# A change to a kernel

A Trainium2 kernel in raw Bass. Each change is traced through the code before it is run; then its result is given, and at the end why.

## The inputs

From the reference program:

~~~python
D_MODEL = 1024
BATCH = 1
SEQ = 512
DEPTH = 2
HEAD_DIM = 64
N_HEADS_A = 6
DILATED_PATTERNS = ((128, 1), (512, 4), (2048, 16))
N_HEADS_B = 6
Q_LORA_RANK = 384
KV_LORA_RANK = 256
QK_NOPE_DIM = 64
QK_ROPE_DIM = 32
V_HEAD_DIM = 64
ROPE_BASE = 10000.0
MLA_Q_BLOCK = 128
N_HEADS_C = 4
GRID_W = 64
NA_ROWS = 8
NA_COLS = 16
NA_COL_BLOCK = 16
NA_COL_SPAN = 32
WIDTH_A = N_HEADS_A * HEAD_DIM
WIDTH_B = N_HEADS_B * V_HEAD_DIM
WIDTH_C = N_HEADS_C * HEAD_DIM
MIX_WIDTH = WIDTH_A + WIDTH_B + WIDTH_C
SPLIT_SIZES = (WIDTH_A, WIDTH_A, WIDTH_A, Q_LORA_RANK, KV_LORA_RANK, QK_ROPE_DIM, WIDTH_C, WIDTH_C, WIDTH_C)
IN_COLS = sum(SPLIT_SIZES)
D_FF = 2816
N_EXPERTS = 8
TOP_K = 2
D_FF_EXPERT = 3584
MOE_BLOCK = 128
RMS_EPS = 1e-6
NEG_INF = -1e30
kernel_name = "hybrid_dilated_mla_neighbourhood_moe_encoder"
_drawn_inputs = setup_inputs
def setup_inputs(seed: int = 0) -> dict:
    key = jax.random.key(seed)
    ks = jax.random.split(key, 24)
    f32 = jnp.float32
    n_dense = (DEPTH + 1) // 2
    n_moe = DEPTH // 2
    res = (2 * DEPTH) ** -0.5
    def normal(k, shape, fan_in, gain=1.0):
        return jax.random.normal(k, shape, f32) * (gain * fan_in ** -0.5)
    def norm_gain(k, shape):
        return 1.0 + 0.02 * jax.random.normal(k, shape, f32)
    return {
        "x": jax.random.normal(ks[0], (BATCH, SEQ, D_MODEL), f32),
        "g_mix": norm_gain(ks[1], (DEPTH, D_MODEL)),
        "w_in": normal(ks[2], (DEPTH, D_MODEL, IN_COLS), D_MODEL),
        "g_q": norm_gain(ks[3], (DEPTH, Q_LORA_RANK)),
        "g_kv": norm_gain(ks[4], (DEPTH, KV_LORA_RANK)),
        "w_uq": normal(ks[5], (DEPTH, Q_LORA_RANK, N_HEADS_B * (QK_NOPE_DIM + QK_ROPE_DIM)), Q_LORA_RANK),
        "w_ukv": normal(ks[6], (DEPTH, KV_LORA_RANK, N_HEADS_B * (QK_NOPE_DIM + V_HEAD_DIM)), KV_LORA_RANK),
        "rpb": 0.1 * jax.random.normal(ks[7], (DEPTH, N_HEADS_C, 2 * NA_ROWS - 1, 2 * NA_COLS - 1), f32),
        "g_out_a": norm_gain(ks[8], (DEPTH, WIDTH_A)),
        "g_out_b": norm_gain(ks[9], (DEPTH, WIDTH_B)),
        "g_out_c": norm_gain(ks[10], (DEPTH, WIDTH_C)),
        "w_o": normal(ks[11], (DEPTH, MIX_WIDTH, D_MODEL), MIX_WIDTH, res),
        "g_ffn": norm_gain(ks[12], (DEPTH, D_MODEL)),
        "w1": normal(ks[13], (n_dense, D_MODEL, D_FF), D_MODEL),
        "w3": normal(ks[14], (n_dense, D_MODEL, D_FF), D_MODEL),
        "w2": normal(ks[15], (n_dense, D_FF, D_MODEL), D_FF, res),
        "w_router": normal(ks[16], (n_moe, D_MODEL, N_EXPERTS), D_MODEL),
        "e_w1": normal(ks[17], (n_moe, N_EXPERTS, D_MODEL, D_FF_EXPERT), D_MODEL),
        "e_w3": normal(ks[18], (n_moe, N_EXPERTS, D_MODEL, D_FF_EXPERT), D_MODEL),
        "e_w2": normal(ks[19], (n_moe, N_EXPERTS, D_FF_EXPERT, D_MODEL), D_FF_EXPERT, res),
        "g_final": norm_gain(ks[20], (D_MODEL,)),
    }
def setup_inputs(seed=0):
    import zlib
    import numpy as np
    out = dict(_drawn_inputs(seed))
    spreads = {}
    factors = {'g_q': 5.59,
     'g_kv': 3.313,
     'g_out_a': 4.992,
     'g_out_b': 4.04,
     'g_out_c': 5.026,
     'g_ffn': 3.173,
     'g_final': 2.965}
    for name, (base, spread) in spreads.items():
        noise = np.random.default_rng([zlib.crc32(name.encode()), seed]).standard_normal(out[name].shape)
        drawn = base * np.exp(spread * noise) if base else spread * noise
        out[name] = __import__('jax').numpy.asarray(drawn.astype(out[name].dtype))
    for name, factor in factors.items():
        out[name] = (out[name] * factor).astype(out[name].dtype)
    return out
~~~

## The kernel

This version passes the check below. Parts that the changes do not touch are left out, as marked.

~~~python
from contextlib import ExitStack
import concourse.bass as bass
from concourse import mybir
F32 = mybir.dt.float32
F32R = mybir.dt.float32r
U32 = mybir.dt.uint32
I32 = mybir.dt.int32
ALU = mybir.AluOpType
ACT = mybir.ActivationFunctionType
AX = mybir.AxisListType
P = 128
SEQ, D, LAYERS = 512, 1024, 2
NT = SEQ // P
ND = D // P
HD = 64
HA, HB, HC = 6, 6, 4
NH = HA + HB + HC
RQ, RKV, ROPE = 384, 256, 32
QKB = HD + ROPE
WA, WB, WC = HA * HD, HB * HD, HC * HD
IN_COLS = 3 * WA + RQ + RKV + ROPE + 3 * WC
COL_QA, COL_KA, COL_VA = 0, WA, 2 * WA
COL_B = 3 * WA
COL_QC = COL_B + RQ + RKV + ROPE
COL_KC, COL_VC = COL_QC + WC, COL_QC + 2 * WC
DB = RQ + RKV + ROPE
DFF = 2816
NE, DFE = 8, 3584
GRID, NAR, NAC = 64, 8, 16
EPS = 1e-6
NEG = -1e30
STRIP = 2 * SEQ - P
UNIT = 2 * P
NU = (2 * SEQ) // UNIT + NE - 1
PADW = 128
RING = 6144
T_ID = 0
T_EPS = T_ID + P
T_COS = T_EPS + 1
T_SIN = T_COS + NT * HB * 16
T_DIST = T_SIN + NT * HB * 16
T_AMASK = T_DIST + STRIP
T_CMASK = T_AMASK + STRIP
T_TRI = T_CMASK + GRID
T_ONES = T_TRI + P
T_UNIT = T_ONES + P
T_E = T_UNIT + NU * NE
T_W = T_E + NE
PAIRS = [("A", 0), ("A", 1), ("A", 2), ("B", 0), ("B", 1), ("B", 2), ("C", 0), ("C", 1)]
STEPS = NH * NT
FT = DFF // P
FE = DFE // P
ARENA = 25472
ROWS = 2 * D
FC = 4
CHUNKS = FE // FC
SLOTS = 7
SLOT = ND * FC * P
PARTS = 3 * CHUNKS
EHS = 4
GIVEN_GU, GIVEN_FREE, GIVEN_Y, GIVEN_TURN = FE, 4, 4, 2
Y_TURNS = {2: (0, 1), 4: (2, 3)}
CLASSES = [128, 132, 136, 140, 144, 148, 152, 156, 160, 168, 176, 184, 192, 208, 224, 256]
HIGH = -(1 << 12)
WS = 3
VS = 3
GROUPS = [(0, WA), (WA, WA + WB), (WA + WB, D)]
CH = DFF // UNIT
SLOPES = [2.0 ** (-8.0 * (h + 1) / HA) for h in range(HA)]
QSCALE = {"A": HD ** -0.5, "B": QKB ** -0.5, "C": HD ** -0.5}
ROT = 6
def front_jobs():
    j = []
    for t in range(NT + 1):
        j += [(("hT", t, i), "AD"[i]) for i in range(2)] if t < NT else []
        j += [(("cb", t - 1, i), "AD"[i]) for i in range(2)] if t else []
    j += [(("v", t, i), "AD"[i]) for t in range(NT) for i in range(2)]
    j += [(("cT", t, i), "AD"[i]) for t in range(NT) for i in range(2)]
    j += [(("qn", t, i), "A") for t in range(NT) for i in range(2)]
    j += [(("kvn", t, i), "D") for t in range(NT) for i in range(2)]
    j += prep_jobs(0)
    j += [(("S", 0), "D"), (("S", 1), "D")]
    for g in range(STEPS):
        if g + 2 < STEPS:
            j.append((("S", g + 2), "X" if PAIRS[(g + 2) // 8][0] == "B" else "D"))
        j.append((("PT", g), "AD"[g % 2]))
        p, k = g // 8, g % 8
        if p + 1 < len(PAIRS):
            j += prep_at(p + 1, k)
    for t in range(NT + 1):
        j += [(("yT", t, i), "AD"[i]) for i in range(2)] if t < NT else []
        j += [(("op", t - 1, 0), "D")] if t else []
    return j
def second_norm_jobs(l):
    j = []
    for t in range(NT + 2):
        j += [(("op", t, 1), "D")] if t < NT else []
        j += [(("h2", t - 1, i), "AD"[i]) for i in range(2)] if 1 <= t <= NT else []
        j += [(("lg", t - 2), "D")] if t >= 2 and l == LAYERS - 1 else []
    return j
def prep_jobs(p):
    if PAIRS[p][0] == "B":
        return [(("qk", p, w, i), "D") for i in range(2) for w in range(2)]
    return [(("qk", p, w), "D") for w in range(2)]
def prep_at(p, k):
    js = prep_jobs(p)
    at = [1, 2, 3, 4] if len(js) == 4 else [1, 3]
    return [js[at.index(k)]] if k in at else []
def dense_jobs():
    j = [((m, f), "AD"[m == "u"]) for f in range(FT) for m in ("g", "u")]
    j += [(("d", i, t), "D") for i in range(2) for t in range(NT)]
    return j
def moe_front_jobs():
    return [(("lt",), "D"), (("rk",), "D")]
def split_order():
    order = [("w", 0), ("w", 1), ("x", 0), ("w", 2), ("x", 1), ("x", 2), ("x", 3)]
    order += [("w", j) for j in range(WS, 2 * FT)] + [("h", 0), ("v", 0), ("v", 1)]
    for f in range(1, FT):
        order += [("h", f), ("v", f + 1)]
    return order + [("v", n) for n in range(FT + 1, 2 * FT)]
SPLITS = split_order()
def split_of(kind, j):
    return SPLITS.index((kind, j))
class Jobs:
    def __init__(self):
        self.at, self.who, self.nth, self.count = {}, [], [], {"A": 0, "D": 0, "X": 0}
        self.exps = 0
        for l in range(LAYERS):
            for name, who in front_jobs() + second_norm_jobs(l) + (dense_jobs() if l == 0 else moe_front_jobs()):
                self.at[(l,) + name] = len(self.who)
                self.who.append(who)
                if who == "X":
                    self.nth.append(l * STEPS + name[1] + 1)
                else:
                    self.count[who] += 1
                    self.nth.append(self.count[who])
        self.n = len(self.who)
    def bank(self, *name):
        return self.at[name] % ROT
    def filled(self, *name):
        return self.at[name] + 1
    def emptied(self, *name):
        return self.nth[self.at[name]]
def trunk(nc, a):
    J = Jobs()
    ctx = ExitStack()
    with ctx:
        def sb(name, cols, dt=F32, rows=P):
            return ctx.enter_context(nc.sbuf_tensor(name, [rows, cols], dt))
        def sem(name):
            return ctx.enter_context(nc.semaphore(name))
        ps = ctx.enter_context(nc.psum_tensor("ps", [P, 8, 512], F32))
# ... lines 153 to 163 left out
        def part(n):
            s = off[0]
            off[0] += n
            assert off[0] <= ARENA, off[0]
            return A0[:, s:s + n]
# ... lines 169 to 193 left out
        pt = soft[:, 3 * SEQ:5 * SEQ].rearrange("p (b s) -> p b s", b=2)
# ... lines 195 to 211 left out
        xh3, xl3 = (v[:, :].rearrange("p (k s) -> p k s", k=ND) for v in (x_high, x_low))
        h_high = nc.alloc_sbuf_tensor_at("h_high", [P, FT * SEQ], F32R, offset=A0_at)
        h_low0 = nc.alloc_sbuf_tensor_at("h_low_0", [P, SEQ], F32R, offset=A0_at + 4 * (FT + 26) * SEQ)
        hh3 = h_high[:, :].rearrange("p (f s) -> p f s", f=FT)
# ... lines 216 to 218 left out
        v_parts = [w_parts[:, o:o + 2 * SEQ].rearrange("p (j c) -> p j c", j=2) for o in (4 * D, 5 * D, 3 * D)]
        w5 = w_parts[:, :].rearrange("p (b j k c) -> p b j k c", b=WS, j=2, k=ND)
        at = (FT + 22) * SEQ
        high = A0[:, at:at + 2 * D].rearrange("p (b k c) -> p b k c", b=2, k=ND)
# ... lines 223 to 247 left out
        XT = hT[:, 0:ND * UNIT].rearrange("p (k s) -> p k s", k=ND)
        back = A0[:, 0:8 * D].rearrange("p (n d) -> p n d", n=2 * NT)
        used = [0]
        def rt(*shape):
            n = 1
            for d in shape:
                n *= d
            v = gains[:, 2 * D + used[0]:2 * D + used[0] + n]
            used[0] += n
            return v.rearrange("p (a b) -> p a b", a=shape[0]) if len(shape) == 2 else v
        logit, top, lot0, lot1, both = (rt(NT, NE) for _ in range(5))
# ... lines 259 to 265 left out
        planf = rt(3 * NU + 2)
        hot_at = rt(NT)
        plan = rt(3 * NU + 2).bitcast(I32)
        slot = rt(NT * 2).bitcast(U32)
        wr = rt(ND * NE).rearrange("p (k e) -> p k e", k=ND)
        rows_dram = nc.dram_tensor("rows_by_slot", [(NU + 2) * UNIT, D], F32).ap()
        y_dram = nc.dram_tensor("results_by_slot", [(NU + 1) * UNIT, D], F32).ap()
        pad_dram = nc.dram_tensor("padded_bias", [GRID, LAYERS * HC * 15, PADW], F32).ap()
        loaded = [sem("ring_loaded_0"), sem("ring_loaded_1")]
        tab_in, gains_in = sem("tables_loaded"), sem("gains_loaded")
        x_in = [sem(f"x_loaded_{t}") for t in range(NT)]
        ident_in, mix_in = sem("identity_loaded"), sem("first_gain_loaded")
        act_link = sem("act_order")
        rpb_in, pad_set, pad_out = sem("position_bias_loaded"), sem("pad_set"), sem("pad_stored")
        filled = sem("banks_filled")
        heads_high = sem("high_parts_of_heads_made")
        emptied = {"A": sem("banks_emptied_by_act"), "D": sem("banks_emptied_by_dve"), "X": sem("exponentials_done")}
        sq_done, rms_ready = sem("square_sums_done"), sem("rms_ready")
        h_ready = sem("normed_rows_ready")
        lat_ready = sem("latents_normed")
        rope_ready = sem("rope_done")
        nmax_ready = sem("row_maxima_ready")
        pv_done = sem("head_steps_accumulated")
        o_out = sem("head_outputs_stored")
        strip_ready, strip_in, strip_half = sem("strips_ready"), sem("strips_loaded"), sem("strip_half_built")
        y_ready = sem("group_rows_ready")
        gains_free = sem("gains_free")
        dve_link = sem("dve_order")
        out_done = sem("output_stored")
        masked, low_made, high_made = sem("bits_masked"), sem("low_parts_made"), sem("high_parts_made")
        fin_ready, sums_ready = sem("final_rows_ready"), sem("final_sums_ready")
        filled_before, router_in = sem("rows_filled_before_scatter"), sem("router_loaded")
# ... lines 298 to 308 left out
        def wsrc(ap, c0, n):
            return ap[:, c0:c0 + n].rearrange("(k p) c -> p k c", p=P)
        def entry(key, loads, last):
            entries.append((key, loads, last))
        for l in range(LAYERS):
            w_in, w_uq, w_ukv, w_o = (a[n][l] for n in ("w_in", "w_uq", "w_ukv", "w_o"))
# ... lines 315 to 323 left out
            if l == 0:
                w1, w3, w2 = a["w1"][0], a["w3"][0], a["w2"][0]
                for c in range(CH):
                    entry((l, "f", c), [(0, 8, UNIT, wsrc(w1, UNIT * c, UNIT)),
                                        (8 * UNIT, 8, UNIT, wsrc(w3, UNIT * c, UNIT))], ("split", "w", 4 * c + 3))
                for i in range(2):
                    for c in range(2):
                        entry((l, "w2", i, c),
                              [(0, FT // 2, 512, w2[c * DFF // 2:(c + 1) * DFF // 2, 512 * i:512 * i + 512]
                                .rearrange("(k p) c -> p k c", p=P))],
                              ("split", "v", i * FT + (c + 1) * FT // 2 - 1))
        n_of = {e[0]: n for n, e in enumerate(entries)}
        loads_to = [0, 0]
        full_at = []
        for n, e in enumerate(entries):
            loads_to[n % 2] += 16 * len(e[1])
            full_at.append(loads_to[n % 2])
        def wview(key, i=0):
            n = n_of[key]
            o, k, c, _ = entries[n][1][i]
            s = (n % 2) * RING + o
            return ring[:, s:s + k * c].rearrange("p (k c) -> p k c", k=k)
        def layer_gains(l):
            return [(g_mix, a["g_mix"][l]), (g_ffn, a["g_ffn"][l]),
                    (g_out[:, 0:WA], a["g_out_a"][l]), (g_out[:, WA:WA + WB], a["g_out_b"][l]),
                    (g_out[:, WA + WB:], a["g_out_c"][l]), (g_q, a["g_q"][l]), (g_kv, a["g_kv"][l])]
        NG = 7
        block = ctx.enter_context(nc.Block())
        def parts_free(engine, kind, j):
            if kind == "w" and j >= WS:
                engine.wait_ge(filled, J.filled(0, "gu"[(j - WS) % 2], (j - WS) // 2))
            elif kind == "v" and j < VS:
                engine.wait_ge(filled, J.filled(0, "u", FT - 2 if j < 2 else FT - 1))
            elif kind == "v" and j - VS == FT - 1:
                engine.wait_ge(filled, J.filled(0, "d", 0, NT - 1))
            elif kind == "v":
                engine.wait_ge(w2_used, j - VS + 1 - (j - VS >= FT))
        @block.sync
        def _(sp):
            sp.dma_start(x3[:, 0, :], a["x"][0, 0:P, :]).then_inc(x_in[0], 16)
            sp.dma_start(tab[:, 0:T_COS], a["tables"][:, 0:T_COS]).then_inc(ident_in, 16)
            sp.dma_start(g_mix, a["g_mix"][0].partition_broadcast(P)).then_inc(mix_in, 16)
            sp.dma_start(x3[:, 1, :], a["x"][0, P:2 * P, :]).then_inc(x_in[1], 16)
            for n, (key, loads, last) in enumerate(entries):
                if n >= 2:
                    last_use = entries[n - 2][2]
                    if last_use[0] == "split":
                        sp.wait_ge(low_made, split_of(*last_use[1:]) + 1)
                    else:
                        sp.wait_ge(filled, J.filled(*last_use))
                for (o, k, c, src) in loads:
                    s = (n % 2) * RING + o
                    sp.dma_start(ring[:, s:s + k * c].rearrange("p (k c) -> p k c", k=k), src)\
                        .then_inc(loaded[n % 2], 16)
                if n == 0:
                    for t in range(2, NT):
                        sp.dma_start(x3[:, t, :], a["x"][0, t * P:(t + 1) * P, :]).then_inc(x_in[t], 16)
                    sp.dma_start(tab[:, T_COS:], a["tables"][:, T_COS:]).then_inc(tab_in, 16)
            L = LAYERS - 1
            def load_part(e, p):
                c, m = divmod(p, 3)
                if m < 2:
                    src = a[("e_w1", "e_w3")[m]][0][e][:, c * FC * P:(c + 1) * FC * P].rearrange("(k p) c -> p k c", p=P)
                    sp.dma_start(gate_up[p % SLOTS], src).then_inc(slot_in[p % SLOTS], 16)
                else:
                    src = a["e_w2"][0][e][c * FC * P:(c + 1) * FC * P, :].rearrange("(f p) c -> p f c", p=P)
                    sp.dma_start(down[p % SLOTS], src).then_inc(slot_in[p % SLOTS], 16)
            def slot_used(u, p):
                c, m = divmod(p, 3)
                sp.wait_ge(dn_done if m == 2 else gu_filled, u * FE + (c * FC + FC + GIVEN_GU))
            sp.wait_ge(pv_done, LAYERS * STEPS)
            for p in range(SLOTS - 3):
                load_part(0, p)
# ... lines 397 to 423 left out
        def _(pool):
# ... lines 425 to 429 left out
            for dst, src in layer_gains(0)[1:]:
                pool.dma_start(dst, src.partition_broadcast(P)).then_inc(gains_in, 16)
            pool.wait_ge(rpb_in, 16)
            pool.wait_ge(tab_in, 16)
# ... lines 434 to 437 left out
            for l in range(LAYERS):
                for n in range(HA + HC):
# ... lines 440 to 454 left out
                    else:
                        h = n - HA
                        for r in range(2):
# ... lines 458 to 460 left out
                            pool.dma_start(buf[r * GRID:(r + 1) * GRID, :]
                                           .rearrange("p (a c) -> p a c", a=14), src).then_inc(strip_in, 16)
                        pool.wait_ge(strip_in, 32 * (l * HC + h + 1))
                        b3 = buf.rearrange("p (a c) -> p a c", a=14)
                        cm = tab[:, T_CMASK:T_CMASK + GRID].unsqueeze(1).to_broadcast([P, 14, GRID])
                        nc.gpsimd.tensor_tensor(b3, b3, cm, ALU.add).then_inc(strip_ready, 1)
                if l == 0:
# ... lines 468 to 470 left out
                    for dst, src in layer_gains(1):
                        pool.dma_start(dst, src.partition_broadcast(P)).then_inc(gains_in, 16)
            pool.wait_ge(y_ready, LAYERS * NT)
            pool.dma_start(wr, a["w_router"][0].rearrange("(k p) e -> p k e", p=P)).then_inc(router_in, 16)
# ... lines 475 to 501 left out
        def _(pe):
            pe.wait_ge(ident_in, 16)
            def take(*name):
                n = J.at[name]
                if n >= ROT:
                    pe.wait_ge(emptied[J.who[n - ROT]], J.nth[n - ROT])
                return ps[:, n % ROT, :]
            def arrived(key):
                n = n_of[key]
                pe.wait_ge(loaded[n % 2], full_at[n])
            def emptied_upto(*name):
                pe.wait_ge(emptied[J.who[J.at[name]]], J.emptied(*name))
            def turn(job, srcs):
                b = take(*job)
                for i, s in enumerate(srcs):
                    w = s.shape[1]
                    last = nc.tensor.transpose(b[0:w, i * P:(i + 1) * P], s, ident)
                last.then_inc(filled, 1)
            def rows_times(job, lhsT, w, kt, t, c0, n):
                b = take(*job)
                for k in range(kt):
                    last = nc.tensor.matmul(b[:, 0:n], lhsT[:, k, t * P:(t + 1) * P], w[:, k, c0:c0 + n],
                                            start=(k == 0), stop=(k == kt - 1))
                last.then_inc(filled, 1)
            def cols_times(job, w, c0):
                b = take(*job)
                for k in range(ND):
                    last = nc.tensor.matmul(b[:, :], w[:, k, c0:c0 + P], hT3[:, k, :],
                                            start=(k == 0), stop=(k == ND - 1))
                last.then_inc(filled, 1)
            def parts_made(n):
                pe.wait_ge(low_made, n + 1)
                pe.wait_ge(high_made, n + 1)
            def norm_turn(l, name, t):
                rows = h4 if name == "h2" else mixed
                pe.wait_ge(h_ready, (2 * l + (name == "h2")) * NT + t + 1)
                for i in range(2):
                    turn((l, name, t, i), [rows[:, t, (4 * i + k) * P:(4 * i + k + 1) * P] for k in range(4)])
            def turned_rows_stored(l, name, t):
                emptied_upto(l, name, t, 0)
                emptied_upto(l, name, t, 1)
            def prep(l, name):
                p, w = name[1], name[2]
                kind, pp = PAIRS[p]
                if kind == "B":
                    h = 2 * pp + name[3]
                    src = kvn4 if w else qn4
                    turn((l,) + name, [src[:, t, h, 0:QKB] for t in range(NT)])
                    return
                key = (l, "qk" + kind)
                arrived(key)
                cols_times((l,) + name, wview(key), (WA if kind == "A" else WC) * w + P * pp)
            def logits(t):
                turned_rows_stored(LAYERS - 1, "h2", t)
                b = take(LAYERS - 1, "lg", t)
                for k in range(ND):
                    last = nc.tensor.matmul(b[0:NE, 0:P], wr[:, k, :], hT3[:, k, t * P:(t + 1) * P],
                                            start=(k == 0), stop=(k == ND - 1))
                last.then_inc(filled, 1)
            for l in range(LAYERS):
# ... lines 562 to 582 left out
                for t in range(NT):
                    for i in range(2):
                        rows_times((l, "qn", t, i), cT[:, 0:3, :], wview((l, "uq"), 0), 3, t, 3 * QKB * i, 3 * QKB)
                for t in range(NT):
                    for i in range(2):
                        rows_times((l, "kvn", t, i), cT[:, 3:5, :], wview((l, "uq"), 1), 2, t, 3 * P * i, 3 * P)
                for name, _ in prep_jobs(0):
                    prep(l, name)
                def scores(g):
                    h, t = divmod(g, NT)
                    p, i = divmod(h, 2)
                    kind = PAIRS[p][0]
                    if t == 0:
# ... lines 596 to 600 left out
                        q, k = qkh[0:QKB, p % 2, 0, i, at], qkh[0:QKB, p % 2, 1, i, :]
                        nc.tensor.matmul(b[:, :], q, kl4[0:QKB, p % 2, i, :], start=True, stop=False)
                        nc.tensor.matmul(b[:, :], ql4[0:QKB, p % 2, i, at], k, start=False, stop=False)
                        nc.tensor.matmul(b[:, :], q, k, start=False, stop=True).then_inc(filled, 1)
                        return
                    q = qkh[:, p % 2, 0, i, t * P:(t + 1) * P]
                    nc.tensor.matmul(b[:, :], q, kl4[:, p % 2, i, :], start=True, stop=False)
                    nc.tensor.matmul(b[:, :], q, qkh[:, p % 2, 1, i, :], start=False, stop=True).then_inc(filled, 1)
                scores(0)
                scores(1)
                def weigh(g):
                    h, t = divmod(g, NT)
                    p, i = divmod(h, 2)
                    kind, pp = PAIRS[p]
                    emptied_upto(l, "PT", g)
                    if t == 0 and l * NH + h >= 2:
                        pe.wait_ge(o_out, l * NH + h - 1)
                    ob = ps[:, ROT + h % 2, :]
                    for k in range(NT):
                        if kind == "B":
                            v = kvn4[:, k, 2 * pp + i, HD:160]
                        else:
                            c = P * pp + (WA if kind == "C" else 0)
                            v = vac3[:, k, c:c + P]
                        last = nc.tensor.matmul(ob[:, t * P:t * P + v.shape[1]], pt[:, g % 2, k * P:(k + 1) * P], v,
                                                start=(k == 0), stop=(k == NT - 1))
                    last.then_inc(pv_done, 1)
                for g in range(STEPS):
                    p = g // 8
                    if g + 2 < STEPS:
                        scores(g + 2)
                    pe.wait_ge(emptied["X"], l * STEPS + g + 1)
                    turn((l, "PT", g), [pr[:, g % 3, k * P:(k + 1) * P] for k in range(NT)])
                    if g:
                        weigh(g - 1)
                    if p + 1 < len(PAIRS):
                        for name, _ in prep_at(p + 1, g % 8):
                            if PAIRS[p + 1][0] == "B":
                                pe.wait_ge(rope_ready, l + 1)
                            prep(l, name)
                weigh(STEPS - 1)
                arrived((l, "o", 0))
                for t in range(NT + 1):
# ... lines 644 to 672 left out
                        def product(f, t):
                            v = v_parts[(i * FT + f) % VS]
                            parts = ((hl3[f], 0), (hh3[:, f, :], 1), (hh3[:, f, :], 0))
                            for n, (h, j) in enumerate(parts):
                                last = nc.tensor.matmul(banks[t], h[:, t * P:(t + 1) * P], v[:, j, :],
                                                        start=(f == 0 and n == 0), stop=(f == FT - 1 and n == 2))
                            return last
# ... lines 680 to 722 left out
            def rows_turned(i):
                for k in range(2):
                    for r in range(2):
                        last = nc.tensor.transpose(ps[:, 6 + i % 2, (2 * k + r) * P:(2 * k + r + 1) * P],
                                                   rows[:, r, (2 * i + k) * P:(2 * i + k + 1) * P], ident)
                last.then_inc(turned, 1)
            def next_rows_turned(u, i):
                pe.wait_ge(rows_in, u * 16 + 16)
                pe.wait_ge(turn_out, u * 8 + (4 + i + 3 + GIVEN_TURN))
                rows_turned(i)
            def results_turned(u, i):
                pe.wait_ge(y_out, u * 4 + GIVEN_Y)
                pe.wait_ge(turn_out, u * 8 + (i + 3 + GIVEN_TURN))
                for r in range(2):
                    for k in range(2):
                        last = nc.tensor.transpose(ps[:, 6 + i % 2, (2 * r + k) * P:(2 * r + k + 1) * P],
                                                   yT[:, 2 * i + k, r * P:(r + 1) * P], ident)
                last.then_inc(turned, 1)
            def part_in(u, p):
                pe.wait_ge(slot_in[p % SLOTS], (u * (PARTS // SLOTS) + (p // SLOTS + 1)) * 16)
            def gate_up_step(u, f, n):
                c, i = divmod(f, FC)
                pe.wait_ge(gu_free, u * FE + (f - 1 + GIVEN_FREE))
                for m in range(2):
                    if i == 0:
                        part_in(u, 3 * c + m)
                    w = gate_up[(3 * c + m) % SLOTS]
                    for k in range(ND):
                        last = nc.tensor.matmul(ps[:, f % 2, m * UNIT:m * UNIT + n], w[:, k, i * P:(i + 1) * P],
                                                XT[:, k, 0:n], start=(k == 0), stop=(k == ND - 1))
                last.then_inc(gu_filled, 1)
# ... lines 754 to 785 left out
            def body_of(n):
                return f"unit_of_up_to_{n}"
# ... lines 788 to 813 left out
        def _(act):
            def bank(*name):
                act.wait_ge(filled, J.filled(*name))
                return ps[:, J.bank(*name), :]
            def copy_out(dst, job, n=512):
                nc.scalar.copy(dst, bank(*job)[:, 0:n]).then_inc(emptied["A"], 1)
            roots = [0, 0]
            def root(n):
                roots[0] += 1
                act.wait_ge(sq_done, roots[0])
                nc.scalar.activation(rms[:, 0:n], ssq[:, 0:n], ACT.Sqrt).then_inc(rms_ready, 1)
            links = [0]
            def square(src, col, scratch=hr[:, 1, :]):
                n = src.shape[1]
                if links[0]:
                    act.wait_ge(act_link, links[0])
                links[0] += 1
                nc.scalar.activation(scratch[:, 0:n], src, ACT.Square, scale=n ** -0.5,
                                     accum_out=ssq[:, col:col + 1]).then_inc(act_link, 1)
            def own_root(c0, c1):
                roots[1] += 1
                act.wait_ge(act_link, links[0])
                nc.scalar.activation(rms[:, c0:c1], ssq[:, c0:c1], ACT.Sqrt, bias=eps).then_inc(rms_ready, 1)
            def x_root(t, *scratch):
                square(x3[:, t, :], t, *scratch)
                own_root(t, t + 1)
            def group(l, i):
                c0, c1 = GROUPS[i]
                act.wait_ge(o_out, l * NH + c1 // HD)
                for t in range(NT):
                    square(on[:, t, c0:c1], 3 * t + i)
            act.wait_ge(ident_in, 16)
            def split(job):
                l, name, t, i = job
                return hT3[:, 4 * i:4 * i + 4, t * P:(t + 1) * P]
            def prep(l, name):
                p, w = name[1], name[2]
                kind, pp = PAIRS[p]
                if kind == "B":
                    b = bank(l, *name)
                    nc.scalar.copy(qkh[0:QKB, p % 2, w, name[3], :], b[0:QKB, :]).then_inc(heads_high, 1)
                    return
                b = bank(l, *name)
                for i in range(2):
                    own = slice(i * HD, (i + 1) * HD)
                    if w == 0:
                        last = nc.scalar.mul(qkh[own, p % 2, 0, i, :], b[own, :], QSCALE[kind])
                    else:
                        for to in (slice(0, HD), slice(HD, P)):
                            last = nc.scalar.copy(qkh[to, p % 2, 1, i, :], b[own, :])
                last.then_inc(heads_high, 1)
            def prep_mine(js, l):
                for name, who in js:
                    prep(l, name)
            def first_norm_turned(l, t):
                if t < NT:
                    copy_out(split((l, "hT", t, 0)), (l, "hT", t, 0))
                if t:
                    copy_out(cn[:, t - 1, 0:RQ], (l, "cb", t - 1, 0), RQ)
            def second_norm_turned(l, t):
                copy_out(split((l, "h2", t, 0)), (l, "h2", t, 0))
                if l == 0:
                    high_part("x", t)
            def high_part(kind, j):
                if (kind, j) not in SPLITS:
                    return
                n = split_of(kind, j)
                act.wait_ge(masked, n + 1)
                if kind in "xh":
                    act.wait_ge(low_made, n + 1)
                else:
                    parts_free(act, kind, j)
                dst = {"x": lambda: xh3[:, :, j * P:(j + 1) * P], "w": lambda: w5[:, j % WS, 0, :, :],
                       "h": lambda: hh3[:, j, :], "v": lambda: v_parts[j % VS][:, 0, :]}[kind]()
                src = high[:, n % 2] if kind in "xw" else high[:, n % 2].rearrange("p k c -> p (k c)")[:, 0:SEQ]
                nc.scalar.copy(dst, src).then_inc(high_made, 1)
            def expo(l, g):
                h, t = divmod(g, NT)
                act.wait_ge(nmax_ready, l * STEPS + g + 1)
                if l * STEPS + g >= 3:
                    ll, gg = divmod(l * STEPS + g - 3, STEPS)
                    act.wait_ge(filled, J.filled(ll, "PT", gg))
                if t == 0 and l * NH + h >= 2:
                    act.wait_ge(o_out, l * NH + h - 1)
                src = ps[:, J.bank(l, "S", g), :] if PAIRS[h // 2][0] == "B" else sc[:, g % 2, :]
                nc.scalar.activation(pr[:, g % 3, :], src, ACT.Exp, bias=nmx[:, g % 4:g % 4 + 1],
                                     accum_out=ls[:, h % 2, t:t + 1]).then_inc(emptied["X"], 1)
            for l in range(LAYERS):
                for t in range(NT):
                    if l:
# ... lines 904 to 910 left out
                    first_norm_turned(l, t)
                root(2 * NT)
                for t in range(NT):
                    copy_out(vac3[:, t, 0:WA], (l, "v", t, 0), WA)
                for t in range(NT):
                    copy_out(cT[:, 0:3, t * P:(t + 1) * P], (l, "cT", t, 0), 3 * P)
                for t in range(NT):
                    for i in range(2):
                        b = bank(l, "qn", t, i)
                        nc.scalar.mul(qn4[:, t, 3 * i:3 * i + 3, :], b[:, 0:3 * QKB], QSCALE["B"])\
                            .then_inc(emptied["A"], 1)
                prep_mine(prep_jobs(0), l)
                expo(l, 0)
                expo(l, 1)
                for g in range(STEPS):
                    if g % 2 == 0:
                        b = bank(l, "PT", g)
                        if l * STEPS + g >= 2:
                            act.wait_ge(pv_done, l * STEPS + g - 1)
                        nc.scalar.copy(pt[:, 0, :], b).then_inc(emptied["A"], 1)
                    if g + 2 < STEPS:
                        expo(l, g + 2)
                    if g // 8 + 1 < len(PAIRS):
                        prep_mine(prep_at(g // 8 + 1, g % 8), l)
                    if g in (HA * NT + 4, (HA + HB) * NT + 4):
                        group(l, 0 if g < (HA + HB) * NT else 1)
                group(l, 2)
                own_root(0, 3 * NT)
                for t in range(NT):
                    copy_out(split((l, "yT", t, 0)), (l, "yT", t, 0))
                for t in range(NT):
                    act.wait_ge(emptied["D"], J.emptied(l, "op", t, 1))
                    x_root(t, A0[:, NT * D:NT * D + D] if l == 0 else yT[:, ND // 2:, :].rearrange("p k s -> p (k s)"))
                    if l == 0 and t < WS:
                        high_part("w", t)
                    if t:
                        second_norm_turned(l, t - 1)
                second_norm_turned(l, NT - 1)
                if l == 0:
                    for f in range(FT):
                        high_part("w", 2 * f + WS)
                        if f == FT - 1:
                            for kj in ("h", 0), ("v", 0), ("v", 1):
                                high_part(*kj)
                        b = bank(l, "g", f)
                        if f >= 2:
                            act.wait_ge(emptied["D"], J.emptied(l, "u", f - 2))
                        nc.scalar.activation(sil[:, f % 2, :], b, ACT.Silu).then_inc(emptied["A"], 1)
                        high_part("w", 2 * f + WS + 1)
                    for kj in SPLITS[split_of("h", 1):]:
                        high_part(*kj)
            act.wait_ge(gates_sub, 1)
# ... lines 963 to 967 left out
            def rows_out(u, i, before):
                act.wait_ge(turned, u * 8 + (before + i + 1))
                nc.scalar.copy(XT[:, 2 * i:2 * i + 2, :], ps[:, 6 + i % 2, :]).then_inc(turn_out, 1)
            def results_out(u, i):
                act.wait_ge(turned, u * 8 + (4 + i + 1))
                if i == 0:
                    act.wait_ge(y_stored, u * 16 + 16)
                nc.scalar.copy(yrow[:, :, 2 * P * i:2 * P * (i + 1)],
                               ps[:, 6 + i % 2, :].rearrange("p (r c) -> p r c", r=2)).then_inc(turn_out, 1)
                if i == 3:
                    act.wait_ge(turn_out, u * 8 + (8 + GIVEN_TURN))
                    act.dma_start(y_dram[bass.ds(u * UNIT, UNIT), :].rearrange("(b p) d -> p b d", p=P), yrow)\
                        .then_inc(y_stored, 16)
# ... lines 981 to 999 left out
        def _(dve):
            links = [0]
            def link(ins):
                links[0] += 1
                ins.then_inc(dve_link, 1)
                dve.wait_ge(dve_link, links[0])
            def bank(*name):
                dve.wait_ge(filled, J.filled(*name))
                return ps[:, J.bank(*name), :]
            def copy_out(dst, job, n=512):
                nc.vector.tensor_copy(dst, bank(*job)[:, 0:n]).then_inc(emptied["D"], 1)
            def square(src, scratch, col, width):
                link(nc.vector.tensor_tensor_reduce(scratch, src, src, 1.0 / width, 0.0, ALU.mult, ALU.add,
                                                    ssq[:, col:col + 1]))
            roots = [0]
            def roots_in(c0, c1):
                roots[0] += 1
                dve.wait_ge(rms_ready, roots[0])
                link(nc.vector.reciprocal(rr[:, c0:c1], rms[:, c0:c1]))
            def inverse(n):
                nc.vector.tensor_scalar(ssq[:, 0:n], ssq[:, 0:n], EPS, None, ALU.add).then_inc(sq_done, 1)
                roots_in(0, n)
            def norm_rows(l, name, gain, ready, between):
                out = h4 if name == "h2" else mixed
                def normed(t):
                    roots_in(t, t + 1)
                    nc.vector.scalar_tensor_tensor(out=out[:, t, :], in0=x3[:, t, :], scalar=rr[:, t:t + 1],
                                                   in1=gain, op0=ALU.mult, op1=ALU.mult).then_inc(h_ready, 1)
# ... lines 1028 to 1080 left out
            def row_max(l, g):
                h, t = divmod(g, NT)
                kind = PAIRS[h // 2][0]
                b = bank(l, "S", g)
                if l * STEPS + g >= 4:
                    dve.wait_ge(emptied["X"], l * STEPS + g - 3)
                m = mx[:, g % 4:g % 4 + 1]
                if kind == "B":
                    link(nc.vector.tensor_reduce(m, b, AX.X, ALU.max))
                else:
                    n = h if kind == "A" else h - HB
                    if t == 0:
                        dve.wait_ge(strip_ready, l * (HA + HC) + n + 1)
                    if l * STEPS + g >= 2:
                        dve.wait_ge(emptied["X"], l * STEPS + g - 1)
                    s = SEQ - P - P * t
                    nc.vector.tensor_tensor_reduce(sc[:, g % 2, :], b, st[:, n % 2, s:s + SEQ], 1.0, NEG * 4,
                                                   ALU.add, ALU.max, m).then_inc(emptied["D"], 1)
                    dve.wait_ge(emptied["D"], J.emptied(l, "S", g))
                nc.vector.tensor_scalar(nmx[:, g % 4:g % 4 + 1], m, -1.0, None, ALU.mult).then_inc(nmax_ready, 1)
            def head_out(l, h):
                p, i = divmod(h, 2)
                kind, pp = PAIRS[p]
                dve.wait_ge(emptied["X"], l * STEPS + NT * h + NT)
                link(nc.vector.reciprocal(rl[:, h % 2, :], ls[:, h % 2, :]))
                dve.wait_ge(pv_done, l * STEPS + NT * h + NT)
                c = ROPE if kind == "B" else HD * i
                o = ps[:, ROT + h % 2, :].rearrange("p (t c) -> p t c", t=NT)[:, :, c:c + HD]
                r = rl[:, h % 2, :].unsqueeze(2).to_broadcast([P, NT, HD])
                nc.vector.tensor_tensor(on[:, :, h * HD:(h + 1) * HD], o, r, ALU.mult).then_inc(o_out, 1)
            def rotate(x1, x2, cos, sin, n):
                w = [sc_flat[:, i * 384:i * 384 + n * 16].rearrange("p (n c) -> p n c", c=16) for i in range(2)]
                w += [st_flat[:, i * 384:i * 384 + n * 16].rearrange("p (n c) -> p n c", c=16) for i in range(2)]
                for dst, s, f in ((w[0], x1, cos), (w[1], x2, sin), (w[2], x1, sin), (w[3], x2, cos)):
                    last = nc.vector.tensor_tensor(dst, s, f, ALU.mult)
                link(last)
                nc.vector.tensor_tensor(x1, w[0], w[1], ALU.subtract)
                return nc.vector.tensor_tensor(x2, w[2], w[3], ALU.add)
            sc_flat = soft[:, 5 * SEQ:7 * SEQ]
            st_flat = soft[:, 3 * SEQ:5 * SEQ]
            def add_to_x(l, job, t, i):
                xs = x3[:, t, 512 * i:512 * i + 512]
                nc.vector.tensor_tensor(xs, bank(l, *job), xs, ALU.add).then_inc(emptied["D"], 1)
            def low_part(kind, j):
                if (kind, j) not in SPLITS:
                    return
                n = split_of(kind, j)
                f = j // 2
                if kind == "x":
                    dve.wait_ge(emptied["A"], J.emptied(0, "h2", j, 0))
                    dve.wait_ge(emptied["D"], J.emptied(0, "h2", j, 1))
                    src, dst = hT3[:, :, j * P:(j + 1) * P], xl3[:, :, j * P:(j + 1) * P]
                elif kind == "h":
                    dve.wait_ge(emptied["D"], J.emptied(0, "u", j))
                    src, dst = hid[:, j, :], hl3[j]
                else:
                    if kind == "w":
                        e, v = n_of[(0, "f", f // 2)], wview((0, "f", f // 2), j % 2)
                        src, dst = v[:, :, (f % 2) * P:(f % 2) * P + P], w5[:, j % WS, 1, :, :]
                    else:
                        i, k = divmod(j, FT)
                        c, k = divmod(k, FT // 2)
                        e, src, dst = n_of[(0, "w2", i, c)], wview((0, "w2", i, c))[:, k, :], v_parts[j % VS][:, 1, :]
                    dve.wait_ge(loaded[e % 2], full_at[e])
                top_part = high[:, n % 2] if kind in "xw" else high[:, n % 2].rearrange("p k c -> p (k c)")[:, 0:SEQ]
                if n >= 2:
                    dve.wait_ge(high_made, n - 1)
                    dve.wait_ge(low_made, n - 1)
                nc.vector.tensor_scalar(top_part.bitcast(I32), src.bitcast(I32), HIGH, None, ALU.bitwise_and)\
                    .then_inc(masked, 1)
                dve.wait_ge(masked, n + 1)
                if kind == "h" and j:
                    dve.wait_ge(filled, J.filled(0, "u", FT - 1))
                else:
                    parts_free(dve, kind, j)
                nc.vector.tensor_tensor(dst, src, top_part, ALU.subtract).then_inc(low_made, 1)
            def attention_added(t):
                add_to_x(l, ("op", t, 1), t, 1)
                if l == 0 and t < WS:
                    low_part("w", t)
            def second_norm_between(t):
                if 1 <= t <= NT:
                    copy_out(hT3[:, 4:8, (t - 1) * P:t * P], (l, "h2", t - 1, 1))
                    if l == 0:
                        low_part("x", t - 1)
                if t >= 2 and l == LAYERS - 1:
                    logits_out(t - 2)
            def logits_out(t):
                V.tensor_copy(logitT[:, t * P:(t + 1) * P], bank(LAYERS - 1, "lg", t)[0:NE, 0:P])\
                    .then_inc(emptied["D"], 1)
            tt, V = nc.vector.tensor_tensor, nc.vector
            for l in range(LAYERS):
                def latent(t):
                    copy_out(cn[:, t, RQ:DB], (l, "cb", t, 1), RKV + ROPE)
                if l:
                    dve.wait_ge(gains_in, 16 * (2 * NG - 1))
                    norm_rows(l, "hT", g_mix, lambda t: add_to_x(l - 1, ("d", 1, t), t, 1), latent)
                else:
                    dve.wait_ge(mix_in, 16)
                    norm_rows(l, "hT", g_mix, lambda t: dve.wait_ge(x_in[t], 16), latent)
                    dve.wait_ge(gains_in, 16 * (NG - 1))
                    dve.wait_ge(tab_in, 16)
# ... lines 1183 to 1188 left out
                for t in range(NT):
                    nc.vector.scalar_tensor_tensor(out=cn[:, t, 0:RQ], in0=cn[:, t, 0:RQ], scalar=rr[:, t:t + 1],
                                                   in1=g_q, op0=ALU.mult, op1=ALU.mult)
                    kv = cn[:, t, RQ:RQ + RKV]
                    nc.vector.scalar_tensor_tensor(out=kv, in0=kv, scalar=rr[:, NT + t:NT + t + 1],
                                                   in1=g_kv, op0=ALU.mult, op1=ALU.mult).then_inc(lat_ready, 1)
                for t in range(NT):
# ... lines 1196 to 1202 left out
                for t in range(NT):
                    for i in range(2):
                        b = bank(l, "kvn", t, i)[:, 0:3 * P].rearrange("p (h w c) -> p h w c", h=3, w=2)
                        kv = kvn4[:, t, 3 * i:3 * i + 3, :]
                        nc.vector.tensor_copy(kv[:, :, 0:HD], b[:, :, 0, :])
                        nc.vector.tensor_copy(kv[:, :, QKB:160], b[:, :, 1, :]).then_inc(emptied["D"], 1)
                prep_mine(prep_jobs(0), l)
                for t in range(NT):
                    nc.vector.tensor_copy(kvn4[:, t, :, HD:QKB], kr[:, t, :].unsqueeze(1).to_broadcast([P, HB, ROPE]))
                dve.wait_ge(emptied["A"], J.emptied(l, "qn", NT - 1, 1))
                q3 = qn.rearrange("p (n c) -> p n c", c=QKB)
                cosq = tab[:, T_COS:T_SIN].rearrange("p (n c) -> p n c", c=16)
                sinq = tab[:, T_SIN:T_DIST].rearrange("p (n c) -> p n c", c=16)
                rotate(q3[:, :, HD:HD + 16], q3[:, :, HD + 16:QKB], cosq, sinq, NT * HB).then_inc(rope_ready, 1)
                dve.wait_ge(rope_ready, l + 1)
                row_max(l, 0)
                row_max(l, 1)
                for g in range(STEPS):
                    if g + 2 < STEPS:
                        row_max(l, g + 2)
                    if g % 2 == 1:
                        b = bank(l, "PT", g)
                        if l * STEPS + g >= 2:
                            dve.wait_ge(pv_done, l * STEPS + g - 1)
                        nc.vector.tensor_copy(pt[:, 1, :], b).then_inc(emptied["D"], 1)
                    if g % NT == 1 and g > 1:
                        head_out(l, g // NT - 1)
                    if g // 8 + 1 < len(PAIRS):
                        prep_mine(prep_at(g // 8 + 1, g % 8), l)
                head_out(l, NH - 1)
                dve.wait_ge(o_out, (l + 1) * NH)
                roots_in(0, 3 * NT)
                for t in range(NT + 2):
                    if t < NT:
                        for i, (c0, c1) in enumerate(GROUPS):
                            last = nc.vector.scalar_tensor_tensor(out=on[:, t, c0:c1], in0=on[:, t, c0:c1],
                                                                  scalar=rr[:, 3 * t + i:3 * t + i + 1],
                                                                  in1=g_out[:, c0:c1], op0=ALU.mult, op1=ALU.mult)
                        last.then_inc(y_ready, 1)
                    if 1 <= t <= NT:
# ... lines 1243 to 1246 left out
                if l == 0:
                    nc.vector.memset(small[:, 255:256], 0.0).then_inc(gains_free, 1)
                    for f in range(FT):
                        low_part("w", 2 * f + WS)
                        if f == FT - 1:
                            for kj in ("h", 0), ("v", 0), ("v", 1):
                                low_part(*kj)
                        b = bank(l, "u", f)
                        dve.wait_ge(emptied["A"], J.emptied(l, "g", f))
                        nc.vector.tensor_tensor(hid[:, f, :], b, sil[:, f % 2, :], ALU.mult)\
                            .then_inc(emptied["D"], 1)
                        low_part("w", 2 * f + WS + 1)
# ... lines 1259 to 1272 left out
            link(last)
            tt(gap, top[:, :, 1], top[:, :, 0], ALU.subtract).then_inc(gates_sub, 1)
            link(V.tensor_copy(pickf, pick[:, :, 0:2]))
            eno = tab[:, T_E:T_E + NE].unsqueeze(1).to_broadcast([P, NT, NE])
# ... lines 1277 to 1286 left out
            V.tensor_copy(tile_cnt, b[:, P:P + NT * NE].rearrange("p (t e) -> p t e", t=NT)).then_inc(emptied["D"], 1)
# ... lines 1288 to 1310 left out
            def over(v):
                return v.unsqueeze(1).to_broadcast([P, NU, NE])
# ... lines 1313 to 1379 left out
_INS = ["x", "g_mix", "w_in", "g_q", "g_kv", "w_uq", "w_ukv", "rpb", "g_out_a", "g_out_b", "g_out_c", "w_o",
        "g_ffn", "w1", "w3", "w2", "w_router", "e_w1", "e_w3", "e_w2", "g_final"]
def kernel(**inputs):
# ... lines 1383 to 1388 left out
    for name in _INS + ["tables"]:
        v = shape_tables() if name == "tables" else _np.ascontiguousarray(inputs[name])
        arrays[f"in_{name}_dram"] = v
        aps[name] = nc.dram_tensor(f"in_{name}_dram", v.shape, _mybir.dt.from_np(v.dtype), kind="ExternalInput").ap()
    aps["out"] = nc.dram_tensor("out_0_dram", (1, SEQ, D), F32, kind="ExternalOutput").ap()
# ... lines 1394 to 1397 left out
~~~

## The check

Each version is built for the chip and then run in the instruction-level simulator with its race detector on. The run must end, and the outputs must be finite and agree with the reference within bounds. A version can fail by a data race, a semaphore race, a deadlock, NaN or inf, wrong values, a read of memory that it has not written, or a refusal by the build. The simulator fills memory that was never written with NaN and refuses most reads of bytes that still belong to an earlier tile.

## Change 1, to the kernel above

~~~diff
--- before.py
+++ after.py
@@ -83,7 +83,7 @@
     for g in range(STEPS):
         if g + 2 < STEPS:
             j.append((("S", g + 2), "X" if PAIRS[(g + 2) // 8][0] == "B" else "D"))
-        j.append((("PT", g), "AD"[g % 2]))
+        j.append((("PT", g), "D"))
         p, k = g // 8, g % 8
         if p + 1 < len(PAIRS):
             j += prep_at(p + 1, k)
@@ -278,6 +278,7 @@
         act_link = sem("act_order")
         rpb_in, pad_set, pad_out = sem("position_bias_loaded"), sem("pad_set"), sem("pad_stored")
         filled = sem("banks_filled")
+        left_half = sem("left_halves_of_turned_weights_copied")
         heads_high = sem("high_parts_of_heads_made")
         emptied = {"A": sem("banks_emptied_by_act"), "D": sem("banks_emptied_by_dve"), "X": sem("exponentials_done")}
         sq_done, rms_ready = sem("square_sums_done"), sem("rms_ready")
@@ -613,6 +614,7 @@
                     p, i = divmod(h, 2)
                     kind, pp = PAIRS[p]
                     emptied_upto(l, "PT", g)
+                    pe.wait_ge(left_half, l * STEPS + g + 1)
                     if t == 0 and l * NH + h >= 2:
                         pe.wait_ge(o_out, l * NH + h - 1)
                     ob = ps[:, ROT + h % 2, :]
@@ -923,11 +925,10 @@
                 expo(l, 0)
                 expo(l, 1)
                 for g in range(STEPS):
-                    if g % 2 == 0:
-                        b = bank(l, "PT", g)
-                        if l * STEPS + g >= 2:
-                            act.wait_ge(pv_done, l * STEPS + g - 1)
-                        nc.scalar.copy(pt[:, 0, :], b).then_inc(emptied["A"], 1)
+                    b = bank(l, "PT", g)
+                    if l * STEPS + g >= 2:
+                        act.wait_ge(pv_done, l * STEPS + g - 1)
+                    nc.scalar.copy(pt[:, g % 2, 0:UNIT], b[:, 0:UNIT]).then_inc(left_half, 1)
                     if g + 2 < STEPS:
                         expo(l, g + 2)
                     if g // 8 + 1 < len(PAIRS):
@@ -1220,11 +1221,10 @@
                 for g in range(STEPS):
                     if g + 2 < STEPS:
                         row_max(l, g + 2)
-                    if g % 2 == 1:
-                        b = bank(l, "PT", g)
-                        if l * STEPS + g >= 2:
-                            dve.wait_ge(pv_done, l * STEPS + g - 1)
-                        nc.vector.tensor_copy(pt[:, 1, :], b).then_inc(emptied["D"], 1)
+                    b = bank(l, "PT", g)
+                    if l * STEPS + g >= 2:
+                        dve.wait_ge(pv_done, l * STEPS + g - 1)
+                    nc.vector.tensor_copy(pt[:, g % 2, UNIT:SEQ], b[:, UNIT:SEQ]).then_inc(emptied["D"], 1)
                     if g % NT == 1 and g > 1:
                         head_out(l, g // NT - 1)
                     if g // 8 + 1 < len(PAIRS):
~~~

### Trace

1. Hunks in order.
   - `front_jobs`: every `("PT", g)` job becomes a "D" job, where it alternated A/D.
   - New semaphore `left_half`.
   - `weigh(g)` on TensorE: adds `pe.wait_ge(left_half, l * STEPS + g + 1)`.
   - ScalarE loop: on every g it copies bank columns 0:256 to `pt[:, g % 2, 0:UNIT]` and increments `left_half`. Formerly it copied the whole bank on even g and incremented `emptied["A"]`.
   - VectorE loop: on every g it copies columns 256:512 to `pt[:, g % 2, UNIT:SEQ]` and increments `emptied["D"]`. Formerly it copied the whole bank on odd g.

2. Do the "D" ordinals still match the order of increments? `Jobs` counts in list order: S(g+2), PT g, then prep. VectorE runs `row_max(l, g + 2)` (increments D for kinds A and C), then the PT copy, then `head_out` (`o_out`, not D), then `prep_mine`. For g=0 that is S2, PT0, with no prep; for g=1 it is S3, PT1, prep. For B scores S is "X" and `row_max` leaves D alone. At g=62 and 63 there is no S, only PT. The order agrees. The "A" ordinals lose the 32 even PT jobs per layer, and ScalarE loses exactly those increments. All printed waits use `J.emptied` or `J.nth`, so they move with the list. The body of `prep_mine` on VectorE is left out; its place in the sequence is unchanged.

3. Is `left_half` counted properly? ScalarE is its only printed incrementer, one per g, 64 per layer. At l=0, g=0 `weigh` waits for 1; at g=30 for 31; at l=1, g=63 for 128. The values match, and one engine increments in order.

4. Is each half of `pt` written before it is read? `weigh(g)` reads all four blocks, columns 0:512 of slot g%2. It waits through `emptied_upto(l, "PT", g)` for VectorE's columns 256:512 and through `left_half` for ScalarE's 0:256. UNIT is 256, so the halves meet without gap or overlap. Closed by those two waits.

5. Is a `pt` slot overwritten while an older `weigh` reads it? Both writers wait for `pv_done` at `l * STEPS + g - 1`. For g=2 that is 1, meaning weigh(0) completed; for g=33 it is 32, meaning weigh(31); at l=1, g=0 it is 63, meaning weigh(62) of layer 0, the last to use slot 0. At g=1 of layer 1 it is 64. The first two trips have no older reader. Closed.

6. `rotate` uses `soft[:, 3*SEQ:5*SEQ]`, the same bytes as `pt`, as scratch. ScalarE now writes slot 1 as well. Could it write while `rotate` still uses it? PT1 is filled only after the exponentials of g=1, which wait on `nmax_ready` from `row_max(l, 1)`. That follows `dve.wait_ge(rope_ready, l + 1)` on VectorE. For layer 1's `rotate`, layer 0's reads have ended, because `head_out(l, NH - 1)` waited on `pv_done`. Closed.

7. Is the PT bank reused by TensorE before ScalarE has read its left half? `take` now waits only on VectorE's count. The densest stretch has three jobs a step: PT g at n, prep n+1, S(g+3) n+2, PT(g+1) n+3, prep n+4, S(g+4) n+5, PT(g+2) n+6. TensorE issues weigh(g) right after PT(g+1), and it contains the `left_half` wait for g+1. Hence n+6 is issued after that wait. Sparser stretches put n+6 later still. At the end, weigh(63) precedes the `yT` jobs. Write after read is closed by the wait in `weigh`.

8. Could the engines wait in a ring? At a middle trip, g=10, ScalarE waits for PT 10 and `pv_done` 9. PT 10 needs exp 10, which ScalarE issued at step 8. `pv_done` 9 needs weigh(8), issued after PT 9, and `left_half` 9, given at step 8. VectorE at step 10 needs S 12, issued before PT 10, and exp count 11, given at step 8. A `take` for PT 10 needs at the most recent the copy of PT 8, VectorE step 8, whose inputs are all earlier. `head_out` at VectorE steps 4h-3 precedes the expo(4h) that needs `o_out`, issued at ScalarE step 4h-2. No ring shows.

9. Are the operands legal? Both copies read fp32 PSUM and write SBUF, 256 columns on 128 partitions, and ScalarE and VectorE may both read PSUM. Nothing is added to SBUF.

10. What orders the two reads of the bank holding PT g? ScalarE's wait is `J.filled(l, "PT", g)` plus `pv_done`; VectorE's wait is the same pair. At g=0 both wait on the same `filled` value and nothing else. `left_half` is read only by TensorE, and VectorE never waits on it before `tensor_copy`. ScalarE does not wait on `emptied["D"]` for this job either.

11. Take g=20 in pair C or A style steps: ScalarE has issued expo(21) at step 19, VectorE has issued row_max(22). Both can then stand blocked on the PT 20 transposes and be released by the same increment. The reads are `b[:, 0:UNIT]` and `b[:, UNIT:SEQ]`: disjoint bytes, but one 2 KiB bank (512 fp32) and all four quadrants. The Trainium skill's PSUM page says that ScalarE and VectorE accesses to one bank and quadrant at once collide, reads against reads and disjoint columns included, that the hardware does not arbitrate, and that colliding readers mostly get wrong data. So these reads collide whenever they overlap.

12. Did the earlier form avoid this? There each PT bank had one reader, by g%2, and the `("hT", t, 0)` and `("hT", t, 1)` pairs sit in separate banks. Where two engines read a B score bank, ScalarE's Exp waits for `nmax_ready`, after VectorE's maximum. The printed code orders such pairs; the new pair is unordered, 128 times.

13. Ranking. Values, counts, slots and bank reuse all close. The one open place is the unordered ScalarE and VectorE read of one PSUM bank, met first at layer 0, g=0, where both sides can be released by one `filled` increment. Since no byte is shared between a write and a read, the outcome depends on the bank rule being enforced for two reads. The forecast is a data race in the form of a PSUM bank conflict, with a pass as the alternative if two reads are tolerated.

Verdict before the run: it fails with a data race (chance of passing: 36 in 100).

### Result

The version failed with a data race.

~~~text
PsumBankConflict: PSUM bank conflict (core 0): Activation READ(ps) and the earlier DVE READ(ps) both use PSUM bank 5, partitions 0-31, and nothing orders them: the earlier instruction is DVE instruction #98 and engine Activation is only synchronized with DVE instructions through #94.
Prior Instruction I-22473 : DVE TensorCopy wait:S[banks_filled]>=54 out=[dt.float32@attention_arena_set+19840:[[25472, 128], [1, 256]]] in=[dt.float32@ps_set+2816:[[4096, 128], [1, 256]]]  update:S[banks_emptied_by_dve]++1
Current Instruction I-20477 : ACT TensorCopy wait:S[banks_filled]>=54 out=[dt.float32@attention_arena_set+19584:[[25472, 128], [1, 256]]] in=[dt.float32@ps_set+2560:[[4096, 128], [1, 256]]]  update:S[left_halves_of_turned_weights_copied]++1
~~~

## Trying a fix

Steps 10, 11 and 13 found it: both copies of layer 0, g=0 wait only for `banks_filled` 54; offsets 2560 and 2816 lie in bank 5. VectorE's copy must wait for `left_half`, since `emptied["D"]` releases the bank and should follow both reads.

~~~diff
--- before.py
+++ after.py
@@ -1225,4 +1225,5 @@
                     if l * STEPS + g >= 2:
                         dve.wait_ge(pv_done, l * STEPS + g - 1)
+                    dve.wait_ge(left_half, l * STEPS + g + 1)
                     nc.vector.tensor_copy(pt[:, g % 2, UNIT:SEQ], b[:, UNIT:SEQ]).then_inc(emptied["D"], 1)
                     if g % NT == 1 and g > 1:
~~~

The count `l * STEPS + g + 1` is reached by ScalarE's copy of the same g, so all 128 pairs of reads are ordered, and `take` is released only after both. The new risk is a ring: ScalarE's copy g needs PT g, `pv_done` and work given by VectorE up to step g-1, never VectorE's copy g, so none closes. `left_half` has one incrementing engine, and no count or space changes. Left-out lines leave a small doubt. Chance of passing: 90 in 100.

The patched version passed the check.

The patched version passes, so the simulator finds the two reads ordered and no ring; it was not run on a chip. The patch cures the fault: the two reads of one bank can no longer coincide, and both engines still copy half of every PT. It gives up the overlap of the two copies of one g. The `left_half` wait in `weigh` is now implied by `emptied_upto`.

## Why change 1 failed

The Trainium skill's PSUM page gives the rule: two engines on one bank and quadrant at once collide, reads against reads and disjoint columns included. Before the change, `"AD"[g % 2]` with the `g % 2` tests gave each PT bank one reader. A chip would be harmed where the reads overlap, which one shared release makes likely: error 1004 and mostly wrong data by that page (not run).

The trace in hindsight. Step 10 decided it, and it holds; steps 11 and 12 added the bank rule and the former single reader. Recounted: `left_half` reaches 128 at the last `weigh`, `pv_done` 32 at g=33 covers weigh(31), `head_out` falls on steps 4h-3 for the heads with h at least 2 that step 8 needs, and 64 copies by each of the two engines in each of two layers make 128 pairs. The failing run settles the doubt of step 13 in the simulator: it refuses two reads even though no written byte is shared. It reports g=0, the place named as first met. Step 2 left the body of `prep_mine` open, and the finding does not rest on it. The patched version showed no second fault.

To carry over. When two engines access one PSUM bank in the same quadrant, as when its columns are divided between ScalarE and VectorE, look for waits, direct or through another engine, that order the two accesses: even two reads conflict there on disjoint bytes, and a shared wait on the producer does not order them.
